# A change to a kernel

A Trainium2 kernel in raw Bass. Each change is traced through the code before it is run; then its result is given, and at the end why.

## The inputs

From the reference program:

~~~python
D_MODEL = 1024
BATCH = 1
SEQ = 512
DEPTH = 1
D_POOL = D_MODEL // 2
POOL_WINDOWS = (2, 4, 8, 16)
N_POOL_GROUPS = len(POOL_WINDOWS)
POOL_GROUP_DIM = D_POOL // N_POOL_GROUPS
V_HEAD_DIM = 64
N_HEADS = (D_MODEL // 2) // V_HEAD_DIM
D_ATTN = N_HEADS * V_HEAD_DIM
D_MIX = D_POOL + D_ATTN
QK_NOPE_DIM = 64
QK_ROPE_DIM = 32
QK_DIM = QK_NOPE_DIM + QK_ROPE_DIM
Q_LORA_RANK = D_MODEL // 4
KV_LORA_RANK = D_MODEL // 8
ROPE_THETA = 10000.0
Q_BLOCK = 128
D_IN_PROJ = D_POOL + Q_LORA_RANK + KV_LORA_RANK + QK_ROPE_DIM
N_EXPERTS = 32
TOP_K = 4
D_EXPERT = D_MODEL
SWIGLU_ALPHA = 1.702
SWIGLU_LIMIT = 7.0
MOE_BLOCK = 128
RMS_EPS = 1e-6
H_A = 4
DK_A = 128
DV_A = 128
W_A = H_A * DV_A
CONV_W = 4
CHUNK = 64
H_B = 4
R_KV = 128
DV_B = 128
W_B = H_B * DV_B
H_IDX = 8
D_IDX = 64
TOPK_MAX = 256
N_BUCKETS = 32
MAX_EXACT = 16
MAX_DIST = 128
EPS = 1e-6
SPLITS = (3 * W_A, W_A, H_A, H_A, H_B * R_KV, R_KV, W_B, H_IDX * D_IDX, D_IDX, H_IDX)
D_IN = 3792
def setup_inputs(seed=0):
    out = dict(first_inputs(seed))
    for name, value in second_inputs(seed + 1).items():
        if name != "x":
            out[name + "_2"] = value
    return out
def setup_inputs(seed=0):
    import zlib
    import numpy as np
    out = dict(_drawn_inputs(seed))
    spreads = {}
    factors = {'b_gate_up': 8.0,
     'b_down': 8.0,
     'b_ada_2': 4.433,
     'g_gdn_2': 14.35,
     'g_kv_2': 8.0,
     'rel_bias_2': 2.917,
     'g_post_2': 3.882}
    for name, (base, spread) in spreads.items():
        noise = np.random.default_rng([zlib.crc32(name.encode()), seed]).standard_normal(out[name].shape)
        drawn = base * np.exp(spread * noise) if base else spread * noise
        out[name] = __import__('jax').numpy.asarray(drawn.astype(out[name].dtype))
    for name, factor in factors.items():
        out[name] = (out[name] * factor).astype(out[name].dtype)
    return out
~~~

## The kernel

This version passes the check below. Parts that the changes do not touch are left out, as marked.

~~~python
import math
from contextlib import ExitStack
import numpy as np
import concourse.bass as bass
from concourse import mybir
P = 128
F32, BF16, F16 = mybir.dt.float32, mybir.dt.bfloat16, mybir.dt.float16
F32R = mybir.dt.float32r
I32, U32 = mybir.dt.int32, mybir.dt.uint32
ALU = mybir.AluOpType
ACT = mybir.ActivationFunctionType
AX = mybir.AxisListType.X
S, D = 512, 1024
T, KT = S // P, D // P
# ... lines 15 to 21 left out
E, TOPK, DE = 32, 4, 1024
ALPHA, LIMIT = 1.702, 7.0
MAX_EXTRA = 16
BLOCKS = E + MAX_EXTRA
# ... lines 26 to 32 stand in the diff
KEEP = 128
BUCKETS = 32
GROUPS2 = (3208, 0, 512, 1024, 2056, 1536, 2696)
VEC = {}
# ... lines 37 to 45 left out
for _name, _n in (("ident", P), ("ones", P), ("upper", P), ("strict", P), ("negmask", P), ("iota", P),
# ... lines 47 to 51 left out
def constants():
    c = np.zeros((P, NCON), np.float32)
    p = np.arange(P)
    part, free = p[:, None], p[None, :]
# ... lines 56 to 64 left out
    half = ROPE // 2
# ... lines 66 to 105 left out
RING = CHUNKS * 2048
REST = 28632
PARTS_AT = REST - 2 * (PARTS - EARLY) * 2048
def build(nc, a, out):
    with ExitStack() as ctx:
        sems, stages = {}, []
        def sig(name):
            if name not in sems:
                sems[name] = nc.alloc_semaphore(f"{name}_{len(stages)}")
            return sems[name]
# ... lines 116 to 120 left out
        ring = ctx.enter_context(nc.sbuf_tensor("ring", [P, RING], F32))
        rest = ctx.enter_context(nc.sbuf_tensor("rest", [P, REST], F32))
# ... lines 123 to 129 left out
        hi = parts[0:EARLY] + parts[2 * EARLY:EARLY + PARTS]
        lo = parts[EARLY:2 * EARLY] + parts[EARLY + PARTS:]
        bank = [ctx.enter_context(nc.psum_tensor(f"bank{n}", [P, 512], F32)) for n in range(8)]
# ... lines 133 to 155 left out
        m["bias_dram"] = nc.dram_tensor("bias_by_distance", [HB, S + P], F32, kind="Internal").ap()
# ... lines 157 to 163 left out
def con(m, name, n, parts=P):
    return m["con"][0:parts, CON[name]:CON[name] + n]
# ... lines 166 to 168 left out
class Chain:
    def __init__(self, eng, sem):
        self.eng, self.sem, self.n = eng, sem, 0
    def link(self, ins):
        self.n += 1
        ins.then_inc(self.sem, 1)
        self.eng.wait_ge(self.sem, self.n)
# ... lines 176 to 179 left out
def first_block(nc, a, m):
    sig, bank, ring, rest, x = m["sig"], m["bank"], m["ring"], m["rest"], m["x"]
    keep = Place(rest, m["first_free"], REST)
    ident, ones = con(m, "ident", P), con(m, "ones", P)
# ... lines 184 to 222 left out
    turn = mixT.rearrange("p a b -> p (a b)")[:, 2 * S:3 * S]
# ... lines 224 to 230 left out
    hot, hot2, hot3 = (room.take(T * TOPK, E) for _ in range(3))
# ... lines 232 to 243 left out
    with nc.Block() as block:
        @block.sync
        def _(sp):
# ... lines 247 to 249 left out
            rows = [("g_attn", a["g_attn_norm"].rearrange("l (r q) -> (l r) q", q=P)),
# ... lines 251 to 262 left out
            for name, src in rows:
                sp.dma_start(vec[VEC[name]:VEC[name] + src.shape[0], :], src).then_inc(sig("vec_loaded"), 16)
# ... lines 265 to 267 left out
            for k in range(2):
                src = a["w_q_b"][0, k * P:(k + 1) * P, :].rearrange("p (h c) -> p h c", h=H1)
                sp.dma_start(w_q[:, k, :].rearrange("p (h c) -> p h c", h=H1), src[:, :, 0:NOPE]).then_inc(sig("w_q_loaded"), 16)
                sp.dma_start(w_qr[:, k, :].rearrange("p (h c) -> p h c", h=H1), src[:, :, NOPE:QK]).then_inc(sig("w_q_loaded"), 16)
            src = a["w_kv_b"][0].rearrange("p (h c) -> p h c", h=H1)
            sp.dma_start(w_k.rearrange("p (h c) -> p h c", h=H1), src[:, :, 0:NOPE]).then_inc(sig("w_kv_loaded"), 16)
            sp.dma_start(w_v.rearrange("p (h c) -> p h c", h=H1), src[:, :, NOPE:P]).then_inc(sig("w_kv_loaded"), 16)
# ... lines 275 to 303 left out
        def _(pool):
# ... lines 305 to 310 left out
            for k in range(2):
                src = w_qr[:, k, :].rearrange("p (h c) -> p h c", h=H1)
                dst = w_swap[:, k, :].rearrange("p (h c) -> p h c", h=H1)
# ... lines 314 to 316 left out
            for g in range(GROUPS):
# ... lines 318 to 330 left out
                nc.gpsimd.tensor_tensor(pa, pa, uT[:, g, :], ALU.subtract).then_inc(sig("pool_diff"), 1)
        @block.scalar
        def _(act):
# ... lines 334 to 337 left out
            def rsqrt(k, y, v):
                act.wait_ge(sig("var_ready"), k + 1)
                chain.link(nc.scalar.activation(y, v, ACT.Ln))
                nc.scalar.activation(y, y, ACT.Exp, scale=-0.5).then_inc(sig("rsqrt_ready"), 1)
            rsqrt(0, ssi, ssv)
            act.wait_ge(sig("vecT_ready"), 1)
            nc.scalar.activation(silu_t, m["vecT"][:, VEC["c"]:VEC["c"] + 8], ACT.Exp, scale=-1.0).then_inc(sig("c_exp"), 1)
            for k in range(0, KT, 2):
                act.wait_ge(sig("hT_turned"), k + 1)
                nc.scalar.activation(hT[:, k, :], bank[k % 2][:], ACT.Copy, scale=col(m, "g_attn", k)).then_inc(sig("hT_ready0"), 1)
            act.wait_ge(sig("angles_ready"), 1)
            nc.scalar.activation(cos, ang, ACT.Sin).then_inc(sig("cos_ready"), 1)
            nc.scalar.activation(sin, turn, ACT.Sin).then_inc(sig("sin_ready"), 1)
# ... lines 351 to 398 left out
            for f in range(0, 4, 2):
                act.wait_ge(sig("mix_turned"), f + 1)
                nc.scalar.activation(mixT[:, 4 + f, :], bank[f % 2][:], ACT.Copy, scale=col(m, "g_out_attn", f)).then_inc(sig("mixT_ready0"), 1)
# ... lines 402 to 405 left out
            for k in range(0, KT, 2):
                act.wait_ge(sig("h2T_turned"), k + 1)
                nc.scalar.activation(h2T[:, k, :], bank[k % 2][:], ACT.Copy).then_inc(sig("h2T_ready0"), 1)
            for c in range(2):
# ... lines 410 to 416 stand in the diff
        @block.tensor
        def _(pe):
            pe.wait_ge(sig("con_loaded"), 16)
            pe.wait_ge(sig("vec_loaded"), 16 * 13)
            nc.tensor.transpose(bank[7][:, 0:NVEC], vec[0:NVEC, :], ident[0:NVEC, 0:NVEC]).then_inc(sig("vec_turned"), 1)
            for k in range(KT):
                if k >= 2:
                    pe.wait_ge(sig(f"hT_ready{k % 2}"), k // 2)
                for t in range(T):
                    if k == 0:
                        pe.wait_ge(sig("xn_ready"), t + 1)
                    ins = nc.tensor.transpose(bank[k % 2][:, t * P:(t + 1) * P], xn[:, t, k * P:(k + 1) * P], ident)
# ... lines 429 to 492 left out
            def scores(i):
# ... lines 494 to 497 left out
                nc.tensor.matmul(bank[i % 2][:, q0:q0 + P], ident_b, negmask_b, start=False, stop=True, skip_group_check=True).then_inc(sig("scores_ready"), 1)
# ... lines 499 to 520 left out
            for i in range(N_ATT + 2):
# ... lines 522 to 525 left out
                if i - 2 in POOL_TURNS:
                    g = POOL_TURNS.index(i - 2)
                    pe.wait_ge(sig("pool_squared"), g + 1)
                    nc.tensor.matmul(bank[7][:], ones, sq[:, g % 2, :], start=(g == 0), stop=(g == GROUPS - 1), skip_group_check=True).then_inc(sig("pool_summed"), 1)
# ... lines 530 to 588 left out
        def _(dve):
# ... lines 590 to 730 left out
            gate = gate_sum.rearrange("p a b -> p (a b)")
# ... lines 732 to 734 left out
            for c in range(EARLY):
                dve.wait_ge(sig("first_hi"), c + 1)
                V.tensor_tensor(m["lo"][c], ring[:, c * 2048:(c + 1) * 2048], m["hi"][c].bitcast(F32), ALU.subtract).then_inc(sig("first_lo"), 1)
# ... lines 738 to 743 left out
            V.tensor_tensor(m["gates"], best[:, :, 0:TOPK], spread(best[:, :, 0], TOPK), ALU.subtract).then_inc(sig("best_ready"), 1)
# ... lines 745 to 760 left out
            V.tensor_scalar(m["slot"][:, :, 0:E], logits, -1.0, None, ALU.add).then_inc(sig("slot_ready"), 1)
# ... lines 762 to 782 left out
            chain.link(V.tensor_tensor(le, repeat(upto, MAX_EXTRA), spread(con(m, "iota16", MAX_EXTRA), E), ALU.is_le))
            chain.link(V.tensor_reduce(ej, le, AX, ALU.add))
            chain.link(V.tensor_scalar(ej, ej, float(E - 1), None, ALU.min))
# ... lines 786 to 788 left out
            chain.link(V.tensor_tensor(bj, con(m, "iota16", MAX_EXTRA), bj, ALU.subtract))
            chain.link(V.tensor_scalar(m["extra"][:, 0:MAX_EXTRA], bj, 1.0, float(P), ALU.add, ALU.mult))
            chain.link(V.tensor_copy(m["extra_i"][:, MAX_EXTRA:MAX_EXTRA + 1], upto[:, E - 1:E]))
            dve.wait_ge(sig("gateT_turned"), 1)
            V.tensor_copy(gateT.rearrange("p t n -> p (t n)"), bank[5][0:E, :])
def spread(ap, n):
# ... lines 795 to 814 stand in the diff
def expert_places(m, keep):
    f = {}
    f["hot"] = keep.take(T, P, dt=F16)
    f["token"] = keep.take(T, dt=F16)
    f["index"] = keep.take(1, dt=I32)
    f["xg"] = keep.take(D)
# ... lines 821 to 828 left out
    m["b_raw"], m["b_rem"] = over.take(2 * DE), over.take(2 * DE)
    f["gate"], f["sigm"], f["up"], f["act"] = (keep.take(2, 512) for _ in range(4))
# ... lines 831 to 833 left out
def experts(nc, a, m):
    sig, bank, ring = m["sig"], m["bank"], m["ring"]
    keep = Place(m["rest"], m["free"], REST)
    bias_tables(nc, m, keep)
    f = expert_places(m, keep)
# ... lines 839 to 862 stand in the diff
        @block.sync
        def _(sp):
            for q in range(3):
# ... lines 866 to 888 stand in the diff
        @block.gpsimd
        def _(pool):
            for q in range(3):
                r = slice(32 * q, 32 * q + 32)
                src = con(m, "ident", P)[r, 32 * q:32 * q + 32]
                nc.gpsimd.tensor_copy(pick[r, :], src).then_inc(sig("pick_ready"), 1)
                pool.wait_ge(sig("pick_ready"), q + 1)
            pool.wait_ge(sig("index_ready"), 1)
            gather_rows(pool, m, f).then_inc(sig("rows_loaded"), 16)
            with pool.Fori(0, E) as e:
                pool.wait_ge(sig("index_ready"), e + 2)
# ... lines 900 to 957 stand in the diff
            act.wait_ge(sig("b_part0"), 1)
            nc.scalar.activation(b_gu[32:64, :], b_rem[32:64, :], ACT.Copy)
            nc.scalar.activation(b_gu[64:96, :], b_rem[64:96, :], ACT.Copy).then_inc(sig("b_part1"), 1)
# ... lines 961 to 972 stand in the diff
                ins.then_inc(sig("index_done"), 1)
            def turn_rows(n):
                pe.wait_ge(sig("rows_loaded"), 16 * n)
                for h in range(2):
                    for k in range(4):
                        ins = nc.tensor.transpose(bank[5 - h][:, k * P:(k + 1) * P], xg[:, (4 * h + k) * P:(4 * h + k + 1) * P], ident)
# ... lines 979 to 1007 stand in the diff
            pe.wait_ge(sig("index_ready"), 1)
# ... lines 1009 to 1053 stand in the diff
                ins.then_inc(sig("hot_ready"), 1)
# ... lines 1055 to 1071 stand in the diff
                    V.tensor_tensor(flat(xT_lo, h), bank[5 - h][:], flat(xT_hi, h).bitcast(F32), ALU.subtract).then_inc(sig(f"xT_lo{h}"), 1)
# ... lines 1073 to 1105 stand in the diff
            rows_lo(1)
# ... lines 1107 to 1115 stand in the diff
def load_columns(sp, a, m, n):
    dst = m["ring"][:, (n % 3) * 4096:(n % 3 + 1) * 4096].rearrange("p (k n) -> p k n", k=KT)
    return sp.dma_start(dst, a["w_in_2"][0, :, GROUPS2[n]:GROUPS2[n] + 512].rearrange("(k p) n -> p k n", p=P))
def extra_blocks(eng, m):
    return eng.value_load(m["extra_i"][0:1, MAX_EXTRA:MAX_EXTRA + 1], min_val=0, max_val=MAX_EXTRA)
def extra_experts(nc, a, m):
    sig, bank, ring, f = m["sig"], m["bank"], m["ring"], m["f"]
    ident, iota = con(m, "ident", P), con(m, "iota", P)
    hot, xg, xT, gate, sigm, up, act_, actT, y = (f[n] for n in ("hot", "xg", "xT", "gate", "sigm", "up", "act", "actT", "y"))
    def expert(eng, j):
        return eng.value_load(m["extra_i"][0:1, bass.ds(j, 1)], min_val=0, max_val=E - 1)
    with nc.Block() as block:
        @block.sync
        def _(sp):
            n = extra_blocks(sp, m)
            with sp.If(n > 0):
# ... lines 1132 to 1134 left out
                    sp.dma_start(m["y_dram"][(E + b) * P:(E + b + 1) * P, :], y).then_inc(sig("X_filled"), 16)
                sp.wait_ge(sig("X_filled"), 16 * MAX_EXTRA)
                sp.sem_inc(sig("X_fill_done"), 1)
                with sp.Fori(0, n) as j:
# ... lines 1139 to 1145 stand in the diff
                sp.wait_ge(sig("X_slots_loaded"), 32)
        @block.gpsimd
        def _(pool):
            n = extra_blocks(pool, m)
            with pool.If(n > 0):
                with pool.Fori(0, n) as j:
                    pool.wait_ge(sig("X_index_ready"), j + 1)
                    pool.sem_inc(sig("X_gather_begins"), 1)
                    gather_rows(pool, m, f).then_inc(sig("X_rows_loaded"), 16)
        @block.scalar
        def _(act):
            n = extra_blocks(act, m)
            act.sem_inc(sig("X_y_ready"), 1)
            with act.If(n > 0):
                with act.Fori(0, n) as j:
# ... lines 1161 to 1163 left out
                    for h in range(2):
                        act.wait_ge(sig(f"X_gate_ready{h}"), j + 1)
                        nc.scalar.activation(sigm[:, h, :], gate[:, h, :], ACT.Sigmoid, scale=ALPHA).then_inc(sig(f"X_sigm_ready{h}"), 1)
# ... lines 1167 to 1174 left out
                    act.dma_start(m["y_dram"][bass.ds((j + E) * P, P), :], y).then_inc(sig("X_y_stored"), 16)
                    act.wait_ge(sig("X_y_stored"), 16 * j + 16)
        @block.tensor
        def _(pe):
            n = extra_blocks(pe, m)
            pe.sem_inc(sig("X_down_done"), 1)
            with pe.If(n > 0):
                with pe.Fori(0, n) as j:
# ... lines 1183 to 1195 left out
                    for h in range(2):
                        for g in range(2):
                            o = g * DE + h * 512
                            nc.tensor.matmul(bank[2 * h + g][:], m["pick"][0:96, bass.ds(e, 1)].broadcast_to([96, P]), m["b_gu"][0:96, o:o + 512], start=True, stop=False, skip_group_check=True)
                        for c in range(4):
                            w = ring[:, (4 * h + c) * 2048:(4 * h + c + 1) * 2048].rearrange("p (k g n) -> p k g n", k=2, g=2)
                            pe.wait_ge(sig(f"X_chunk_loaded{4 * h + c}"), 32 * j + 32)
# ... lines 1203 to 1212 left out
                    for c in range(4):
# ... lines 1214 to 1216 left out
                        pe.wait_ge(sig(f"X_chunk_loaded{8 + c}"), 32 * j + 32)
                        for k in range(2):
                            for q in range(2):
                                ins = nc.tensor.matmul(bank[6 + q][:], actT[:, 2 * c + k, :], w[:, k, q * 512:(q + 1) * 512],
                                                       start=(c == 0 and k == 0), stop=(c == 3 and k == 1), skip_group_check=True)
                    ins.then_inc(sig("X_down_done"), 1)
        @block.vector
        def _(dve):
            V = nc.vector
            n = extra_blocks(dve, m)
            with dve.If(n > 0):
                with dve.Fori(0, n) as j:
                    e = expert(dve, j)
                    for t in range(T):
                        ins = V.tensor_scalar(hot[:, t, :], iota, m["extra"][:, bass.ds(j, 1)], m["slot"][:, t, bass.ds(e, 1)], ALU.add, ALU.is_equal)
                    ins.then_inc(sig("X_hot_ready"), 1)
                    dve.wait_ge(sig("X_index_done"), j + 1)
                    V.tensor_copy(f["index"], bank[6][:, 0:1]).then_inc(sig("X_index_ready"), 1)
# ... lines 1235 to 1244 stand in the diff
def second_block(nc, a, m, out):
    sig, bank, ring, rest, x = m["sig"], m["bank"], m["ring"], m["rest"], m["x"]
    ident, ones, upper = con(m, "ident", P), con(m, "ones", P), con(m, "upper", P)
    strict, negmask = con(m, "strict", P), con(m, "negmask", P)
    front = Place(ring, 0, 3 * 4096)
    slots = [front.take(KT, 512) for _ in range(3)]
    front = Place(ring, 0, 3 * 4096)
# ... lines 1252 to 1255 left out
    mid = Place(ring, 3 * 4096, 4 * 4096)
# ... lines 1257 to 1270 left out
    rows = [ring[:, 3 * 4096 + n * D:3 * 4096 + (n + 1) * D] for n in range(12)] + [keep.take(D) for _ in range(4)]
# ... lines 1272 to 1294 left out
    half = keep.take(1)
# ... lines 1296 to 1304 left out
    def flat(ap, h):
        return ap[:, h].rearrange("p h n -> p (h n)")
# ... lines 1307 to 1309 left out
    with nc.Block() as block:
        @block.sync
        def _(sp):
# ... lines 1313 to 1320 left out
            for n in range(2, len(GROUPS2)):
# ... lines 1322 to 1324 left out
                if n == 2:
# ... lines 1326 to 1331 left out
                    for h in range(HB):
                        src = bass.AP(m["bias_dram"].tensor, h * (S + P), [[1, P], [1, S]])
                        sp.dma_start(bias[:, h, :], src).then_inc(sig("bias_loaded"), 16)
# ... lines 1335 to 1351 left out
        def _(pool):
            chain = Chain(pool, sig("D_pool_own"))
            def gather_results(results):
                for n in range(T * TOPK):
# ... lines 1356 to 1358 left out
                    pool.indirect_dma_start(out=rows[n], out_offset=None, in_=results,
                                            in_offset=bass.IndirectOffsetOnAxis(ap=m["dest"][:, t, k:k + 1].bitcast(U32), axis=0)).then_inc(sig(f"rows_loaded{t}"), 16)
# ... lines 1361 to 1409 left out
        def _(act):
# ... lines 1411 to 1441 left out
            for t in range(T):
                src = bank[6 + t // 3][:, (t % 3) * 144 + 16:(t % 3) * 144 + 144]
# ... lines 1444 to 1481 left out
            for n in range(12):
                i = 17 + n
                act.wait_ge(sig("tile_done"), i + 1)
                dst = (q_bT, z_a, z_b)[n // 4][:, n % 4, :]
# ... lines 1486 to 1769 left out
        def _(dve):
# ... lines 1771 to 1801 left out
            for i in range(3 * HI):
                t, h = 1 + i // HI, i % HI
                n = (t + 1) * P
                if i == 6:
                    dve.wait_ge(sig("ckv_root"), 1)
                    dve.wait_ge(sig("g_kv_loaded"), 16)
                    for q in range(T):
                        src = bank[6 + q // 3][:, (q % 3) * 144 + 16:(q % 3) * 144 + 144]
# ... lines 1810 to 1876 left out
            for n in range(8):
                dst = (z_a, z_b)[n // 4][:, n % 4, :]
# ... lines 1879 to 1885 left out
            for t in range(T):
# ... lines 1887 to 1891 left out
                last = bank[b0][:].rearrange("p (h n) -> p h n", h=HA)[:, :, P - 1]
# ... lines 1893 to 1997 left out
    sig, bank = m["sig"], m["bank"]
# ... lines 1999 to 2007 left out
        ins = nc.tensor.matmul(bank[4 + i % 2][:, o], cross[:, i % 2, h, :], turned, start=True, stop=True, skip_group_check=True)
# ... lines 2009 to 2028 left out
~~~

## The check

Each version is built for the chip and then run in the instruction-level simulator with its race detector on. The run must end, and the outputs must be finite and agree with the reference within bounds. A version can fail by a data race, a semaphore race, a deadlock, NaN or inf, wrong values, a read of memory that it has not written, or a refusal by the build. The simulator fills memory that was never written with NaN and refuses most reads of bytes that still belong to an earlier tile.

## Change 1, to the kernel above

~~~diff
--- before.py
+++ after.py
@@ -26,7 +26,6 @@
 CHUNKS = 12
 RAW, PARTS = 4, 6
 EARLY = 4
-POOL_CHUNKS = (9, 11)
 HA, HB, HI, DI = 4, 4, 8, 64
 D_IN2 = 3792
 CONV = 4
@@ -410,7 +409,7 @@
                 act.wait_ge(sig("gate_summed"), c + 1)
                 nc.scalar.activation(gate_sum[:, c, :], bank[6 + c][:], ACT.Copy).then_inc(sig("gate_copied"), 1)
             for c in range(EARLY):
-                act.wait_ge(sig(f"chunk_loaded{c}"), 32)
+                act.wait_ge(sig(f"chunk_loaded{c}"), 16)
                 nc.scalar.activation(m["hi"][c], ring[:, c * 2048:(c + 1) * 2048], ACT.Copy).then_inc(sig("first_hi"), 1)
             act.wait_ge(sig("best_ready"), 1)
             nc.scalar.activation(m["gates"], m["gates"], ACT.Exp).then_inc(sig("gates_exp"), 1)
@@ -795,20 +794,27 @@
     return ap.unsqueeze(len(ap.shape)).broadcast_to(list(ap.shape) + [n])
 def repeat(ap, n):
     return ap.unsqueeze(1).broadcast_to([ap.shape[0], n] + list(ap.shape[1:]))
-def load_chunk(sp, a, m, e, c, slot, signal="chunk_loaded"):
+def load_chunk(sp, a, m, e, c, slot):
     dst = m["ring"][0:P, slot * 2048:(slot + 1) * 2048]
+    if c < 8:
+        src = a["w_gate_up"][0, e].rearrange("(k p) n -> p k n", p=P)[:, c, :]
+    else:
+        src = a["w_down"][0, e].rearrange("(k p q) n -> p k (q n)", p=P, q=2)[:, c - 8, :]
+    sp.dma_start(dst, src).then_inc(m["sig"](f"chunk_loaded{c}"), 16)
+def load_extra_chunk(sp, a, m, e, c):
+    dst = m["ring"][0:P, c * 2048:(c + 1) * 2048]
     if c < 8:
         half, k = c // 4, 2 * (c % 4)
         w = a["w_gate_up"][0, e].rearrange("(k p) (g n) -> p k g n", p=P, g=2)
         dst = dst.rearrange("p (k g n) -> p k g n", k=2, g=2)
         for q in range(2):
-            sp.dma_start(dst[:, q], w[:, k + q, :, half * 512:(half + 1) * 512]).then_inc(m["sig"](f"{signal}{c}"), 16)
+            sp.dma_start(dst[:, q], w[:, k + q, :, half * 512:(half + 1) * 512]).then_inc(m["sig"](f"X_chunk_loaded{c}"), 16)
     else:
         k = 2 * (c - 8)
         w = a["w_down"][0, e].rearrange("(k p) n -> p k n", p=P)
         dst = dst.rearrange("p (k n) -> p k n", k=2)
         for q in range(2):
-            sp.dma_start(dst[:, q], w[:, k + q, :]).then_inc(m["sig"](f"{signal}{c}"), 16)
+            sp.dma_start(dst[:, q], w[:, k + q, :]).then_inc(m["sig"](f"X_chunk_loaded{c}"), 16)
 def bias_tables(nc, m, keep):
     m["b_gu"] = keep.take(2 * DE, dt=BF16)
     m["pick"] = keep.take(E, dt=BF16)
@@ -839,24 +845,18 @@
     m["f"] = f
     ident, iota = con(m, "ident", P), con(m, "iota", P)
     b_gu, pick, b_raw, b_rem = m["b_gu"], m["pick"], m["b_raw"], m["b_rem"]
-    hot, xg, xT_hi, xT_lo, gate, sigm, up, act_, actT_hi, actT_lo, y = (
-        f[n] for n in ("hot", "xg", "xT_hi", "xT_lo", "gate", "sigm", "up", "act", "actT_hi", "actT_lo", "y"))
+    hot, xg, xT_hi, xT_lo, sigm, up, act_, actT_hi, actT_lo, y = (
+        f[n] for n in ("hot", "xg", "xT_hi", "xT_lo", "sigm", "up", "act", "actT_hi", "actT_lo", "y"))
     spare = keep.take(1)
     assert keep.at <= PARTS_AT
     hi, lo = m["hi"], m["lo"]
-    BY_POOL = [sum(q <= c for q in POOL_CHUNKS) for c in range(CHUNKS)]
-    BY_VECTOR = [c + 1 - BY_POOL[c] for c in range(CHUNKS)]
+    SIGM_MAX = float(np.float32(1.0 / (1.0 + math.exp(-ALPHA * LIMIT))))
     def raw(c):
         return ring[:, (c % RAW) * 2048:(c % RAW + 1) * 2048]
-    def wait_lo(eng, e, c):
-        if c in POOL_CHUNKS:
-            eng.wait_ge(sig("pool_lo_ready"), len(POOL_CHUNKS) * e + BY_POOL[c])
-        else:
-            eng.wait_ge(sig("lo_ready"), BY_VECTOR[-1] * e + BY_VECTOR[c])
-    def make_lo(eng, e, c):
-        eng.wait_ge(sig("hi_ready"), CHUNKS * e + c + 1)
-        pool = c in POOL_CHUNKS
-        (nc.gpsimd if pool else nc.vector).tensor_tensor(lo[c % PARTS], raw(c), hi[c % PARTS].bitcast(F32), ALU.subtract).then_inc(sig("pool_lo_ready" if pool else "lo_ready"), 1)
+    def wait_lo(eng, i, c):
+        eng.wait_ge(sig("lo_ready"), CHUNKS * i + c + 1)
+    def wait_used(eng, i, c):
+        eng.wait_ge(sig("chunk_used"), CHUNKS * i + c + 1)
     def flat(ap, h):
         return ap[:, 4 * h:4 * h + 4, :].rearrange("p k n -> p (k n)")
     with nc.Block() as block:
@@ -866,23 +866,34 @@
                 sp.dma_start(b_raw[32 * q:32 * q + 32, :], a["b_gate_up"][0]).then_inc(sig("b_raw_loaded"), 16)
             sp.sem_inc(sig("y_stored"), 16)
             def store_rows(e):
-                sp.wait_ge(sig("y_ready"), e + 2)
+                sp.wait_ge(sig("y_ready"), e + 3)
                 sp.dma_start(m["y_dram"][bass.ts(e, P), :], y).then_inc(sig("y_stored"), 16)
-            for c in range(RAW + EARLY, CHUNKS):
-                wait_lo(sp, 0, c - RAW)
-                load_chunk(sp, a, m, 0, c, c % RAW)
-            with sp.Fori(1, E) as e:
-                for c in range(CHUNKS):
-                    if c < RAW:
-                        wait_lo(sp, e - 1, c + CHUNKS - RAW)
-                    else:
-                        wait_lo(sp, e, c - RAW)
-                    load_chunk(sp, a, m, e, c, c % RAW)
-                    if c == CHUNKS - 2:
-                        store_rows(e - 1)
+            def rest_of_turn(i, store):
+                for c in range(RAW, CHUNKS):
+                    wait_lo(sp, i, c - RAW)
+                    load_chunk(sp, a, m, i if c < 8 else i - 1, c, c % RAW)
+                    if c == CHUNKS - 2 and store:
+                        store_rows(i - 2)
+            def next_turn(i):
+                for c in range(RAW):
+                    wait_lo(sp, i, c + CHUNKS - RAW)
+                    load_chunk(sp, a, m, i + 1, c, c)
+            for c in range(RAW):
+                wait_lo(sp, 0, c + 8 - RAW)
+                load_chunk(sp, a, m, 1, c, c)
+            rest_of_turn(1, False)
+            next_turn(1)
+            with sp.Fori(2, E - 1) as i:
+                rest_of_turn(i, True)
+                next_turn(i)
+            rest_of_turn(E - 1, True)
+            for c in range(8, CHUNKS):
+                wait_lo(sp, E - 1, c)
+                load_chunk(sp, a, m, E - 1, c, c % RAW)
+            store_rows(E - 2)
             for n in range(2):
                 for c in (8 + 2 * n, 9 + 2 * n):
-                    wait_lo(sp, E - 1, c)
+                    wait_lo(sp, E, c)
                 load_columns(sp, a, m, n).then_inc(sig(f"slot_loaded{n}"), 16)
             store_rows(E - 1)
             sp.wait_ge(sig("y_stored"), 16 * (E + 1))
@@ -900,58 +911,50 @@
                 pool.wait_ge(sig("rows_turned"), e + 1)
                 pool.sem_inc(sig("gather_begins"), 1)
                 gather_rows(pool, m, f).then_inc(sig("rows_loaded"), 16)
-                for c in POOL_CHUNKS:
-                    make_lo(pool, e, c)
-            pool.wait_ge(sig("index_ready"), E + 2)
-            pool.wait_ge(sig("rows_turned"), E + 1)
-            gather_rows(pool, m, f).then_inc(sig("rows_loaded"), 16)
-            pool.wait_ge(sig("rows_loaded"), 16 * (E + 2))
+            pool.wait_ge(sig("rows_loaded"), 16 * (E + 1))
         @block.scalar
         def _(act):
-            act.sem_inc(sig("y_ready"), 1)
+            act.sem_inc(sig("y_ready"), 2)
             act.sem_inc(sig("hi_ready"), EARLY)
-            def make_hi(e, c):
-                act.wait_ge(sig(f"chunk_loaded{c}"), 32 * e + 32)
-                act.wait_ge(sig("chunk_used"), CHUNKS * e + c + 1)
+            def make_hi(i, c, loads, free=None):
+                act.wait_ge(sig(f"chunk_loaded{c}"), 16 * loads)
+                if free is not None:
+                    wait_used(act, *free)
                 nc.scalar.activation(hi[c % PARTS], raw(c), ACT.Copy).then_inc(sig("hi_ready"), 1)
             def copy_rows(n):
                 for h in range(2):
                     act.wait_ge(sig("rows_turned" if h else "rows_half0"), n)
                     nc.scalar.activation(flat(xT_hi, h), bank[5 - h][:], ACT.Copy).then_inc(sig(f"xT_hi{h}"), 1)
-            def copy_act(h, n):
-                act.wait_ge(sig(f"act_turned{h}"), n)
-                nc.scalar.activation(flat(actT_hi, h), bank[4 + h][:], ACT.Copy).then_inc(sig(f"actT_hi{h}"), 1)
-            def sigmoid(h, n):
-                act.wait_ge(sig(f"gate_ready{h}"), n)
-                nc.scalar.activation(sigm[:, h, :], gate[:, h, :], ACT.Sigmoid, scale=ALPHA).then_inc(sig(f"sigm_ready{h}"), 1)
-            def turn(e, last=False):
-                nc.scalar.activation(spare[0:1, 0:1], con(m, "ident", 1)[0:1], ACT.Sigmoid)
-                for c in (6, 7, 8):
-                    make_hi(e, c)
-                sigmoid(0, e + 1)
-                make_hi(e, 9)
-                make_hi(e, 10)
-                copy_act(0, e + 1)
-                make_hi(e, 11)
-                sigmoid(1, e + 1)
-                copy_rows(e + 2)
-                if not last:
-                    make_hi(e + 1, 0)
-                if not last:
-                    make_hi(e + 1, 1)
-                copy_act(1, e + 1)
-                if not last:
-                    for c in (2, 3, 4):
-                        make_hi(e + 1, c)
-                act.wait_ge(sig("chunk_used"), CHUNKS * e + CHUNKS + PARTS)
-                act.wait_ge(sig("y_stored"), 16 * e + 16)
+            def copy_act(n):
+                for h in range(2):
+                    act.wait_ge(sig(f"act_turned{h}"), n)
+                    nc.scalar.activation(flat(actT_hi, h), bank[4 + h][:], ACT.Copy).then_inc(sig(f"actT_hi{h}"), 1)
+            def sigmoid(i):
+                wait_used(act, i, 7)
+                for h in range(2):
+                    nc.scalar.activation(sigm[:, h, :], bank[h][:], ACT.Sigmoid, scale=ALPHA).then_inc(sig(f"sigm_ready{h}"), 1)
+            def copy_y(i):
+                wait_used(act, i, CHUNKS - 1)
+                act.wait_ge(sig("y_stored"), 16 * i)
                 nc.scalar.activation(y[:, 0:512], bank[6][:], ACT.Copy)
                 nc.scalar.activation(y[:, 512:D], bank[7][:], ACT.Copy).then_inc(sig("y_ready"), 1)
-                if not last:
-                    make_hi(e + 1, 5)
+            def turn(i):
+                nc.scalar.activation(spare[0:1, 0:1], con(m, "ident", 1)[0:1], ACT.Sigmoid)
+                for c in (6, 7):
+                    make_hi(i, c, i + 1, (i, c - PARTS))
+                copy_act(i)
+                for c in (8, 9, 10, 11):
+                    make_hi(i, c, i, (i, c - PARTS))
+                for c in (0, 1):
+                    make_hi(i + 1, c, i + 2, (i, c + PARTS))
+                sigmoid(i)
+                copy_rows(i + 2)
+                for c in (2, 3, 4, 5):
+                    make_hi(i + 1, c, i + 2, (i, c + PARTS))
+                copy_y(i)
             for c in range(EARLY, PARTS):
-                make_hi(0, c)
-            act.wait_ge(sig("b_raw_loaded"), 48)
+                make_hi(0, c, 1)
+            act.wait_ge(sig("b_up_ready"), 1)
             nc.scalar.activation(b_gu[0:96, :], b_raw[0:96, :], ACT.Copy).then_inc(sig("b_part0"), 1)
             copy_rows(1)
             act.wait_ge(sig("b_rem0"), 1)
@@ -961,12 +964,36 @@
             act.wait_ge(sig("b_rem1"), 1)
             act.wait_ge(sig("b_part1"), 1)
             nc.scalar.activation(b_gu[64:96, :], b_rem[64:96, :], ACT.Copy).then_inc(sig("b_gu_ready"), 1)
-            with act.Fori(0, E - 1) as e:
-                turn(e)
-            turn(E - 1, last=True)
+            nc.scalar.activation(spare[0:1, 0:1], con(m, "ident", 1)[0:1], ACT.Sigmoid)
+            for c in (6, 7):
+                make_hi(0, c, 1, (0, c - PARTS))
+            act.sem_inc(sig("hi_ready"), 4)
+            for c in range(PARTS):
+                make_hi(1, c, 2, (0, c + PARTS if c < 2 else c))
+            sigmoid(0)
+            copy_rows(2)
+            with act.Fori(1, E - 1) as i:
+                turn(i)
+            i = E - 1
+            nc.scalar.activation(spare[0:1, 0:1], con(m, "ident", 1)[0:1], ACT.Sigmoid)
+            for c in (6, 7):
+                make_hi(i, c, i + 1, (i, c - PARTS))
+            copy_act(i)
+            for c in (8, 9, 10, 11):
+                make_hi(i, c, i, (i, c - PARTS))
+            act.sem_inc(sig("hi_ready"), 8)
+            sigmoid(i)
+            for c in (8, 9, 10):
+                make_hi(E, c, E, (i, c))
+            act.wait_ge(sig("act_turned0"), E)
+            nc.scalar.activation(flat(actT_hi, 0), bank[4][:], ACT.Copy).then_inc(sig("actT_hi0"), 1)
+            make_hi(E, 11, E, (i, 11))
+            act.wait_ge(sig("act_turned1"), E)
+            nc.scalar.activation(flat(actT_hi, 1), bank[5][:], ACT.Copy).then_inc(sig("actT_hi1"), 1)
+            copy_y(i)
+            copy_y(E)
         @block.tensor
         def _(pe):
-            pe.sem_inc(sig("chunk_used"), PARTS)
             def list_rows():
                 for t in range(T):
                     ins = nc.tensor.matmul(bank[6][:, 0:1], hot[:, t, :], f["token"][:, t:t + 1], start=(t == 0), stop=(t == T - 1))
@@ -979,29 +1006,51 @@
                     ins.then_inc(sig("rows_half0" if h == 0 else "rows_turned"), 1)
             def turn_act(h, n):
                 pe.wait_ge(sig(f"act_ready{h}"), n)
+                cols = act_[:, h, :].rearrange("p (c r q) -> p c q r", c=2, q=2)
                 for k in range(4):
-                    ins = nc.tensor.transpose(bank[4 + h][:, k * P:(k + 1) * P], act_[:, h, k * P:(k + 1) * P], ident)
+                    ins = nc.tensor.transpose(bank[4 + h][:, k * P:(k + 1) * P], cols[:, k // 2, k % 2, :], ident)
                 ins.then_inc(sig(f"act_turned{h}"), 1)
-            def products(e, c, first, last, rows_hi, rows_lo, outs):
-                view = "p (k g n) -> p k g n"
-                w_hi, w_lo = (w[c % PARTS].rearrange(view, k=2, g=2) for w in (hi, lo))
-                wait_lo(pe, e, c)
+            def gate_up(i, c):
+                wait_lo(pe, i, c)
+                w_hi, w_lo = hi[c % PARTS], lo[c % PARTS]
+                for rows, w, first, last in ((xT_hi, w_hi, c == 0, False), (xT_hi, w_lo, False, False), (xT_lo, w_hi, False, c == 7)):
+                    for g in range(4):
+                        ins = nc.tensor.matmul(bank[g][:], rows[:, c, :], w[:, g * 512:(g + 1) * 512], start=first, stop=last, skip_group_check=True)
+                ins.then_inc(sig("chunk_used"), 1)
+            def down(i, c):
+                wait_lo(pe, i, c)
+                w_hi, w_lo = (w[c % PARTS].rearrange("p (k n) -> p k n", k=2) for w in (hi, lo))
                 for k in range(2):
-                    n = 2 * (c % 4) + k
-                    for g in range(2):
-                        nc.tensor.matmul(outs[g], rows_hi[:, n, :], w_hi[:, k, g, :], start=(first and k == 0), stop=False, skip_group_check=True)
-                        nc.tensor.matmul(outs[g], rows_hi[:, n, :], w_lo[:, k, g, :], start=False, stop=False, skip_group_check=True)
-                    for g in range(2):
-                        ins = nc.tensor.matmul(outs[g], rows_lo[:, n, :], w_hi[:, k, g, :], start=False, stop=(last and k == 1), skip_group_check=True)
+                    n = 2 * (c - 8) + k
+                    for rows, w, first, last in ((actT_hi, w_hi, n == 0, False), (actT_hi, w_lo, False, False), (actT_lo, w_hi, False, n == 7)):
+                        for g in range(2):
+                            ins = nc.tensor.matmul(bank[6 + g][:], rows[:, n, :], w[:, k, g * 512:(g + 1) * 512], start=first, stop=last, skip_group_check=True)
                 ins.then_inc(sig("chunk_used"), 1)
-            def gate_up(h, e, c):
-                products(e, 4 * h + c, c == 0, c == 3, xT_hi, xT_lo, (bank[2 * h][:], bank[2 * h + 1][:]))
-            def biases(h, e):
-                for g in range(2):
-                    o = g * DE + h * 512
-                    nc.tensor.matmul(bank[2 * h + g][:], pick[0:96, bass.ds(e, 1)].broadcast_to([96, P]), b_gu[0:96, o:o + 512], start=False, stop=False, skip_group_check=True)
-            def down(c, e):
-                products(e, 8 + c, c == 0, c == 3, actT_hi, actT_lo, (bank[6][:], bank[7][:]))
+            def biases(i):
+                for g in range(4):
+                    nc.tensor.matmul(bank[g][:], pick[0:96, bass.ds(i, 1)].broadcast_to([96, P]), b_gu[0:96, g * 512:(g + 1) * 512], start=False, stop=False, skip_group_check=True)
+            def gate_ups(i, before=None, more=True):
+                pe.wait_ge(sig("xT_lo0"), i + 1)
+                pe.wait_ge(sig("xT_lo1"), i + 1)
+                gate_up(i, 0)
+                gate_up(i, 1)
+                if before is not None:
+                    turn_act(0, before)
+                    turn_act(1, before)
+                gate_up(i, 2)
+                gate_up(i, 3)
+                biases(i)
+                gate_up(i, 4)
+                if more:
+                    pe.wait_ge(sig("hot_ready"), i + 3)
+                    pe.wait_ge(sig("y_ready"), i + 1)
+                    list_rows()
+                gate_up(i, 5)
+                gate_up(i, 6)
+                gate_up(i, 7)
+            def wait_actT(n):
+                for h in range(2):
+                    pe.wait_ge(sig(f"actT_lo{h}"), n)
             pe.wait_ge(sig("hot_ready"), 1)
             list_rows()
             pe.wait_ge(sig("hot_ready"), 2)
@@ -1009,45 +1058,46 @@
             list_rows()
             turn_rows(1)
             pe.wait_ge(sig("pick_ready"), 3)
-            with pe.Fori(0, E) as e:
-                pe.wait_ge(sig("xT_lo0"), e + 1)
-                pe.wait_ge(sig("xT_lo1"), e + 1)
-                pe.wait_ge(sig("gu_free0"), e + 1)
-                gate_up(0, e, 0)
-                gate_up(0, e, 1)
-                gate_up(0, e, 2)
-                pe.wait_ge(sig("b_gu_ready"), 1)
-                biases(0, e)
-                gate_up(0, e, 3)
-                pe.wait_ge(sig("hot_ready"), e + 3)
-                pe.wait_ge(sig("index_ready"), e + 2)
-                pe.wait_ge(sig("y_ready"), e + 1)
-                list_rows()
-                pe.wait_ge(sig("gu_free1"), e + 1)
-                gate_up(1, e, 0)
-                gate_up(1, e, 1)
-                turn_act(0, e + 1)
-                gate_up(1, e, 2)
-                biases(1, e)
-                gate_up(1, e, 3)
-                pe.wait_ge(sig("actT_lo0"), e + 1)
-                turn_rows(e + 2)
-                pe.wait_ge(sig("index_ready"), e + 3)
-                down(0, e)
-                pe.wait_ge(sig("xT_lo0"), e + 2)
-                turn_act(1, e + 1)
-                down(1, e)
-                pe.wait_ge(sig("actT_lo1"), e + 1)
-                down(2, e)
-                down(3, e)
+            pe.wait_ge(sig("b_gu_ready"), 1)
+            pe.wait_ge(sig("index_ready"), 2)
+            gate_ups(0)
+            pe.sem_inc(sig("chunk_used"), 4)
+            turn_rows(2)
+            with pe.Fori(1, E - 1) as i:
+                for h in range(2):
+                    pe.wait_ge(sig(f"act_ready{h}"), i)
+                gate_ups(i, i)
+                wait_actT(i)
+                turn_rows(i + 2)
+                pe.wait_ge(sig("index_ready"), i + 3)
+                for c in range(8, CHUNKS):
+                    down(i, c)
+            i = E - 1
+            for h in range(2):
+                pe.wait_ge(sig(f"act_ready{h}"), i)
+            pe.wait_ge(sig("y_ready"), i + 1)
+            gate_ups(i, i, more=False)
+            wait_actT(i)
+            for c in (8, 9, 10):
+                down(i, c)
+            turn_act(0, E)
+            down(i, 11)
+            turn_act(1, E)
+            pe.sem_inc(sig("chunk_used"), 8)
+            pe.wait_ge(sig("y_ready"), E + 2)
+            for c in range(8, CHUNKS):
+                if c in (8, 10):
+                    pe.wait_ge(sig(f"actT_lo{(c - 8) // 2}"), E)
+                down(E, c)
         @block.vector
         def _(dve):
             chain = Chain(dve, sig("B_vector_own"))
             V = nc.vector
             dve.sem_inc(sig("lo_ready"), EARLY)
-            dve.sem_inc(sig("gu_free0"), 1)
-            dve.sem_inc(sig("gu_free1"), 1)
             chain.link(V.tensor_copy(f["token"], con(m, "token", T)))
+            def make_lo(i, c):
+                dve.wait_ge(sig("hi_ready"), CHUNKS * i + c + 1)
+                V.tensor_tensor(lo[c % PARTS], raw(c), hi[c % PARTS].bitcast(F32), ALU.subtract).then_inc(sig("lo_ready"), 1)
             def list_of(e):
                 for t in range(T):
                     ins = V.tensor_scalar(hot[:, t, :], iota, m["slot"][:, t, bass.ds(e, 1)], None, ALU.is_equal)
@@ -1055,17 +1105,17 @@
             def index(n):
                 dve.wait_ge(sig("index_done"), n)
                 V.tensor_copy(f["index"], bank[6][:, 0:1]).then_inc(sig("index_ready"), 1)
-            def activate(h, n):
-                dve.wait_ge(sig("chunk_used"), n)
-                V.tensor_scalar(gate[:, h, :], bank[2 * h][:], LIMIT, None, ALU.min).then_inc(sig(f"gate_ready{h}"), 1)
-                V.tensor_scalar(up[:, h, :], bank[2 * h + 1][:], LIMIT, -LIMIT, ALU.min, ALU.max).then_inc(sig(f"gu_free{h}"), 1)
-            def finish(h, e):
-                dve.wait_ge(sig(f"gu_free{h}"), e + 2)
-                gated = sig(f"gated{h}")
-                V.scalar_tensor_tensor(out=up[:, h, :], in0=up[:, h, :], scalar=1.0, in1=gate[:, h, :], op0=ALU.add, op1=ALU.mult).then_inc(gated, 1)
-                dve.wait_ge(gated, e + 1)
-                dve.wait_ge(sig(f"sigm_ready{h}"), e + 1)
-                V.tensor_tensor(act_[:, h, :], up[:, h, :], sigm[:, h, :], ALU.mult).then_inc(sig(f"act_ready{h}"), 1)
+            def activate(i):
+                wait_used(dve, i, 7)
+                for h in range(2):
+                    V.tensor_scalar(up[:, h, :], bank[2 + h][:], LIMIT + 1.0, 1.0 - LIMIT, ALU.min, ALU.max).then_inc(sig(f"clipped{h}"), 1)
+                for h in range(2):
+                    dve.wait_ge(sig(f"clipped{h}"), i + 1)
+                    dve.wait_ge(sig(f"sigm_ready{h}"), i + 1)
+                    V.scalar_tensor_tensor(out=up[:, h, :], in0=sigm[:, h, :], scalar=SIGM_MAX, in1=up[:, h, :], op0=ALU.min, op1=ALU.mult).then_inc(sig(f"gated{h}"), 1)
+                for h in range(2):
+                    dve.wait_ge(sig(f"gated{h}"), i + 1)
+                    V.scalar_tensor_tensor(out=act_[:, h, :], in0=bank[h][:], scalar=LIMIT, in1=up[:, h, :], op0=ALU.min, op1=ALU.mult).then_inc(sig(f"act_ready{h}"), 1)
             def rows_lo(n):
                 for h in range(2):
                     dve.wait_ge(sig(f"xT_hi{h}"), n)
@@ -1073,33 +1123,32 @@
             def act_lo(h, n):
                 dve.wait_ge(sig(f"actT_hi{h}"), n)
                 V.tensor_tensor(flat(actT_lo, h), bank[4 + h][:], flat(actT_hi, h).bitcast(F32), ALU.subtract).then_inc(sig(f"actT_lo{h}"), 1)
-            def turn(e, last=False):
-                dve.wait_ge(sig("index_ready"), e + 2)
-                list_of(e + 2)
+            def turn(i):
                 for c in (6, 7):
-                    make_lo(dve, e, c)
-                activate(0, CHUNKS * e + 4 + PARTS)
-                finish(0, e)
-                make_lo(dve, e, 8)
-                dve.wait_ge(sig("rows_loaded"), 16 * e + 32)
-                index(e + 3)
-                make_lo(dve, e, 10)
-                act_lo(0, e + 1)
-                activate(1, CHUNKS * e + 8 + PARTS)
-                finish(1, e)
-                rows_lo(e + 2)
-                if not last:
-                    make_lo(dve, e + 1, 0)
-                act_lo(1, e + 1)
-                if not last:
-                    for c in (1, 2, 3, 4, 5):
-                        make_lo(dve, e + 1, c)
+                    make_lo(i, c)
+                list_of(i + 2)
+                act_lo(0, i)
+                act_lo(1, i)
+                for c in (8, 9, 10):
+                    make_lo(i, c)
+                dve.wait_ge(sig("rows_loaded"), 16 * i + 32)
+                index(i + 3)
+                make_lo(i, 11)
+                for c in (0, 1):
+                    make_lo(i + 1, c)
+                activate(i)
+                rows_lo(i + 2)
+                for c in (2, 3, 4, 5):
+                    make_lo(i + 1, c)
             list_of(0)
             index(1)
             list_of(1)
+            dve.wait_ge(sig("b_raw_loaded"), 48)
+            V.tensor_scalar(b_raw[0:96, DE:2 * DE], b_raw[0:96, DE:2 * DE], 1.0, None, ALU.add).then_inc(sig("b_up_ready"), 1)
             for c in range(EARLY, PARTS):
-                make_lo(dve, 0, c)
+                make_lo(0, c)
             dve.wait_ge(sig("b_part0"), 1)
+            dve.wait_ge(sig("b_up_ready"), 1)
             V.tensor_tensor(b_rem[0:96, :], b_raw[0:96, :], b_gu[0:96, :], ALU.subtract).then_inc(sig("b_rem0"), 1)
             dve.wait_ge(sig("rows_loaded"), 16)
             index(2)
@@ -1107,9 +1156,34 @@
             dve.wait_ge(sig("b_part1"), 1)
             V.tensor_tensor(b_rem[64:96, :], b_rem[64:96, :], b_gu[64:96, :], ALU.subtract).then_inc(sig("b_rem1"), 1)
             dve.wait_ge(sig("b_gu_ready"), 1)
-            with dve.Fori(0, E - 1) as e:
-                turn(e)
-            turn(E - 1, last=True)
+            for c in (6, 7):
+                make_lo(0, c)
+            dve.sem_inc(sig("lo_ready"), 4)
+            list_of(2)
+            for c in range(4):
+                make_lo(1, c)
+            dve.wait_ge(sig("rows_loaded"), 32)
+            index(3)
+            for c in (4, 5):
+                make_lo(1, c)
+            activate(0)
+            rows_lo(2)
+            with dve.Fori(1, E - 1) as i:
+                turn(i)
+            i = E - 1
+            for c in (6, 7):
+                make_lo(i, c)
+            act_lo(0, i)
+            act_lo(1, i)
+            for c in (8, 9, 10, 11):
+                make_lo(i, c)
+            dve.sem_inc(sig("lo_ready"), 8)
+            activate(i)
+            for c in (8, 9, 10):
+                make_lo(E, c)
+            act_lo(0, E)
+            make_lo(E, 11)
+            act_lo(1, E)
 def gather_rows(pool, m, f):
     return pool.indirect_dma_start(out=f["xg"], out_offset=None, in_=m["h2_dram"],
                                    in_offset=bass.IndirectOffsetOnAxis(ap=f["index"].bitcast(U32), axis=0))
@@ -1139,7 +1213,7 @@
                     sp.wait_ge(sig("X_down_done"), j + 1)
                     e = expert(sp, j)
                     for c in range(CHUNKS):
-                        load_chunk(sp, a, m, e, c, c, "X_chunk_loaded")
+                        load_extra_chunk(sp, a, m, e, c)
                 sp.wait_ge(sig("X_down_done"), n + 1)
                 for q in range(2):
                     load_columns(sp, a, m, q).then_inc(sig("X_slots_loaded"), 16)
@@ -1235,10 +1309,10 @@
                     for h in range(2):
                         dve.wait_ge(sig(f"X_gate_up_done{h}"), j + 1)
                         V.tensor_scalar(gate[:, h, :], bank[2 * h][:], LIMIT, None, ALU.min).then_inc(sig(f"X_gate_ready{h}"), 1)
-                        V.tensor_scalar(up[:, h, :], bank[2 * h + 1][:], LIMIT, -LIMIT, ALU.min, ALU.max).then_inc(sig(f"X_up_ready{h}"), 1)
+                        V.tensor_scalar(up[:, h, :], bank[2 * h + 1][:], LIMIT + 1.0, 1.0 - LIMIT, ALU.min, ALU.max).then_inc(sig(f"X_up_ready{h}"), 1)
                         dve.wait_ge(sig(f"X_up_ready{h}"), j + 1)
                         dve.wait_ge(sig(f"X_gate_ready{h}"), j + 1)
-                        V.scalar_tensor_tensor(out=up[:, h, :], in0=up[:, h, :], scalar=1.0, in1=gate[:, h, :], op0=ALU.add, op1=ALU.mult).then_inc(sig(f"X_gated{h}"), 1)
+                        V.tensor_tensor(up[:, h, :], up[:, h, :], gate[:, h, :], ALU.mult).then_inc(sig(f"X_gated{h}"), 1)
                         dve.wait_ge(sig(f"X_gated{h}"), j + 1)
                         dve.wait_ge(sig(f"X_sigm_ready{h}"), j + 1)
                         V.tensor_tensor(act_[:, h, :], up[:, h, :], sigm[:, h, :], ALU.mult).then_inc(sig(f"X_act_ready{h}"), 1)
~~~

### Trace

Step 1. Inventory, in the diff's order.
- `POOL_CHUNKS` goes. `chunk_loaded{c}` waits in the first block drop from 32 to 16.
- `load_chunk` becomes one DMA per chunk (+16). `load_extra_chunk` takes the two-DMA form on `X_chunk_loaded{c}`.
- `experts`: `BY_POOL`, `BY_VECTOR`, `pool_lo_ready` and `gu_free` go. `wait_lo` and `wait_used` count 12 per turn.
- SP: down weights load one turn late; `store_rows(e)` waits `y_ready` e+3.
- Pool: the lo work and the last gather go.
- ACT: `y_ready` starts at 2. New `turn`, prologue, epilogue and mid-stream `sem_inc` on `hi_ready`.
- PE: gate/up covers all four banks 0-3 per chunk; downs in banks 6-7 lag one expert; `sem_inc` on `chunk_used`; new epilogue.
- DVE: bias +1, a new activation order, `sem_inc` on `lo_ready`.
- Extra block: clip to LIMIT+1 and 1-LIMIT, then a plain multiply.

Step 2. Layout of the new chunks. Chunk c<8 is rows c*128..c*128+127 by 2048 columns. `gate_up` uses `xT[:, c, :]` and 512-column pieces: gate in banks 0,1 and up in banks 2,3. `b_gu[0:96, g*512...]` matches. For w_down, `"(k p q) n -> p k (q n)"` puts row k*256+2p+q at partition p. `turn_act` views columns as `(c r q)`, and k gives c=k//2, q=k%2, so its rows agree with `actT[:, 2*(c-8)+k]`. The layouts fit.

Step 3. Load counts. Expert e's chunk c<8 is load e+1, and `make_hi(i, c, i + 1, ...)` asks for 16*(i+1). Down chunks in turn i belong to expert i-1, which is load i, and `make_hi(i, c, i, ...)` asks for that. In the tail SP loads chunks 8..11 of expert E-1 as load 32, and `make_hi(E, 8, E, ...)` asks for 16*32. The first block's own load calls are left out; the old start at RAW+EARLY=8 fits chunks 0..7 being loaded there.

Step 4. Is a raw or hi slot overwritten early? SP loads (1,0) after `wait_lo(0,4)`, lo_ready 5. Chunk (1,4) waits for 13, which needs the DVE skip of 4 plus lo(1,0). `make_hi(i,8)` waits for (i,2), both slot 2. `make_hi(i+1,0)` waits for (i,6), slot 0. In the tail `make_hi(E,8)` waits for (31,8), slot 2. Each reuse has its wait.

Step 5. Lists and gathers. `index(n)` runs for n=1,2,3 and i+3 up to 33. Pool's loop waits index_ready e+2, at most 33, and rows_turned e+1, at most 32; PE's `turn_rows` reaches 32. Gathers total 33, and the final wait is 16*33. DVE asks at most 16*32. Hot is rewritten by `list_of(i+2)` after `index(i+2)` waited for index_done i+2. These counts meet.

Step 6. Banks 0-3. PE waits `act_ready{h}` i before `gate_ups(i)`. In `activate`, act_ready follows sigm_ready, so the readers of banks 0-3 have finished. Banks 4,5: `turn_act` follows xT_lo i+1, and `turn_rows(i+2)` follows `wait_actT(i)`. Nothing overlaps.

Step 7. Mid-stream skips. `pe.sem_inc(sig("chunk_used"), 4)` directly follows eight matmul increments, while ACT and DVE wait for 8. The Trainium skill's PSUM page says that a sequencer-only increment waits only for dispatch, not completion, of earlier work. The same question touches `hi_ready` and `lo_ready`. Whether `sem_inc` is lowered to that kind of instruction is not shown, so a semaphore race is possible but not established.

Step 8. `y_ready`, counted through. ACT starts it with `act.sem_inc(sig("y_ready"), 2)`. The only other increment printed is in `copy_y`. The loop `Fori(1, E - 1)` runs i=1..30 (the end is exclusive, as the old `Fori(0, E - 1)` followed by `turn(E - 1, last=True)` shows). After copy_y(1) it is 3; after copy_y(15), 17; after copy_y(30), 32. PE's list_rows wait in turn 1 is 2, in turn 15 is 16, and in turn 30 is 31. Before the last `gate_ups` it is i+1=32, which is met.

Step 9. Stores. `store_rows(e)` waits e+3, the value after copy_y(e+1). `copy_y(i)` waits y_stored 16*i: copy_y(1) needs 16, the seed, and copy_y(31) needs 496, supplied by `store_rows(29)` in `rest_of_turn(31)`. `store_rows(30)` waits 33, supplied by copy_y(31). `store_rows(31)` waits 34, supplied by copy_y(32). SP's numbering is consistent.

Step 10. The PE tail. PE runs down(31,8..10), `turn_act(0, E)`, down(31,11), `turn_act(1, E)`, skips 8, then executes `pe.wait_ge(sig("y_ready"), E + 2)`, which is 34. Which increment brings 34? ACT runs its remaining work: `copy_y(31)` waits chunk_used 12*31+12=384, which down(31,11) supplies, and raises y_ready to 33. Next is `copy_y(E)`, the only source of 34. It opens with `wait_used(act, 32, 11)`, chunk_used ≥ 12*32+12=396. At this point chunk_used is 384+8=392. The last four increments come from `down(E, c)`, which stand after PE's wait. PE waits for ACT and ACT waits for PE.

Step 11. Could another increment rescue it? `sig` names are made per stage, and no printed line in `experts` raises y_ready elsewhere. The seed of 2 and 31 copies give 33. Early arrival of the skip in Step 7 adds nothing to the totals. SP then stays at `store_rows(31)` as well. The cycle closes on every schedule.

Step 12. Other places. The limit arithmetic min(gate,LIMIT)*min(sigm,SIGM_MAX)*up holds because sigmoid is monotone. Up carries the +1 from the bias in both blocks. `activate` reads one PSUM input per instruction, which is legal. b_up is raised before `b_part0` copies it.

Step 13. Weighing. The possible semaphore race of Step 7 rests on how `sem_inc` is treated. The cycle of Step 10 is certain: PE at y_ready 34 with 33 reached, ACT at chunk_used 396 with 392 reached. The forecast is a deadlock near the end of the experts stage.

Verdict before the run: it deadlocks (chance of passing: 3 in 100).

### Result

The version failed with a semaphore race.

~~~text
SemaphoreRace: Activation (I-2162) increments semaphore 115:hi_ready_1 from 8 to 12 and is not ordered after DVE (I-3002)'s wait for it >= 7, which can be met by Activation (I-2158) (incremented it to 7) and also by this update: on hardware the wait may pass after either.
~~~

## Trying a fix

Step 7: Activation I-2162 is the prologue `sem_inc` raising `hi_ready` 8 to 12, unordered after I-2158, which meets DVE's wait for 7. Each of the six mid-stream skips needs its own engine's completed count first; Step 10's `y_ready` wait must be `E + 1`.

~~~diff
--- before.py
+++ after.py
@@ -968,4 +968,5 @@
             for c in (6, 7):
                 make_hi(0, c, 1, (0, c - PARTS))
+            act.wait_ge(sig("hi_ready"), 8)
             act.sem_inc(sig("hi_ready"), 4)
             for c in range(PARTS):
@@ -982,4 +983,5 @@
             for c in (8, 9, 10, 11):
                 make_hi(i, c, i, (i, c - PARTS))
+            act.wait_ge(sig("hi_ready"), CHUNKS * E)
             act.sem_inc(sig("hi_ready"), 8)
             sigmoid(i)
@@ -1062,4 +1064,5 @@
             pe.wait_ge(sig("index_ready"), 2)
             gate_ups(0)
+            pe.wait_ge(sig("chunk_used"), 8)
             pe.sem_inc(sig("chunk_used"), 4)
             turn_rows(2)
@@ -1084,6 +1087,7 @@
             down(i, 11)
             turn_act(1, E)
+            pe.wait_ge(sig("chunk_used"), CHUNKS * E)
             pe.sem_inc(sig("chunk_used"), 8)
-            pe.wait_ge(sig("y_ready"), E + 2)
+            pe.wait_ge(sig("y_ready"), E + 1)
             for c in range(8, CHUNKS):
                 if c in (8, 10):
@@ -1159,4 +1163,5 @@
             for c in (6, 7):
                 make_lo(0, c)
+            dve.wait_ge(sig("lo_ready"), 8)
             dve.sem_inc(sig("lo_ready"), 4)
             list_of(2)
@@ -1178,4 +1183,5 @@
             for c in (8, 9, 10, 11):
                 make_lo(i, c)
+            dve.wait_ge(sig("lo_ready"), CHUNKS * E)
             dve.sem_inc(sig("lo_ready"), 8)
             activate(i)
~~~

Each skip now follows its engine's wait for 8 in the prologue or 384 in the tail, totals that the engine's own earlier increments reach, so no new cycle arises. `copy_y(E - 1)` brings `y_ready` to 33, which frees banks 6 and 7 and lets `down(E, c)` raise `chunk_used` to 396. The remaining risk is a fault hidden behind the first: a left-out load in the first block, or an unwaited reuse around the peeled turns. A pass is more likely than not. Chance of passing: 80 in 100.

The patched version passed the check.

The run confirms that the six own-engine waits and the `y_ready` wait of `E + 1` together pass; no run tested a hunk alone, and the patched version was not run on a chip. It is a cure: each skip now follows the completed increments before it. Each wait holds its engine at that point until the increments that it counts have arrived. The rest of the change stays.

## Why change 1 failed

An increment that a wait did not count is safe when ordered after the wait, or after the increments that the wait counted; the bare skip had neither. By the Trainium skill's PSUM page, the sequencer waits only for dispatch. With copies 6 and 7 in flight, 6+4 = 10 passes 7, and DVE can read `hi` slot 0 too early on a chip. The passing kernel's skips preceded their semaphores' other increments.

The trace in hindsight. Step 7 found the pattern but left it "possible but not established", because "Whether `sem_inc` is lowered to that kind of instruction is not shown". The PSUM page names semaphore ops as sequencer-only, which was enough to settle it. Step 7 counted for `chunk_used` but not for `hi_ready`, where the message fell.

Step 13 then ranked the tail cycle first. The skip stands in the prologue, before any trip of the loop, and this skip, ordered neither after DVE's wait for 7 nor after the increment that the wait counts, is a fault in whatever order the two increments arrive, so it is met long before the tail.

Steps 8 to 11 hold on recount: `y_ready` reaches 2+31 = 33 against 34, and `chunk_used` reaches 12+30*12+8+4+8 = 392 against 396. That deadlock is in the failing version by its code, though its run stopped earlier and never showed it. The patched version does not have it: the wait is now `E + 1`, which is 33.

To carry over. When a change skips counts with a bare `sem_inc` after engine instructions that raise the same semaphore, check each wait that their increments are meant to meet as if the skip landed before those instructions complete, unless the skip is ordered after that wait or after the increments that it counts. A certain deadlock in the epilogue does not outrank such a race in the prologue.
